# A change to a kernel

A Trainium2 kernel in raw Bass. Each change is traced through the code before it is run; then its result is given, and at the end why.

## The inputs

From the reference program:

~~~python
D_MODEL = 1024
BATCH = 1
SEQ = 256
DEPTH = 1
CHUNK = 64
N_MEM = 256
EPS = 1e-6
NEG_INF = -1e30
N_NORMS = 6
BRANCH_DIM = D_MODEL // 2
N_BRANCH = 3
HEAD_DIM = 64
A_Q_HEADS = BRANCH_DIM // HEAD_DIM
A_KV_HEADS = 2
A_GROUP = A_Q_HEADS // A_KV_HEADS
A_Q_DIM = A_Q_HEADS * HEAD_DIM
A_KV_DIM = A_KV_HEADS * HEAD_DIM
WINDOW = 128
WINDOW_CHUNKS = WINDOW // CHUNK
ATT_BLOCK = 128
SGU_CHUNK = 128
SGU_GROUPS = 4
SGU_DIM = BRANCH_DIM
SGU_GROUP_DIM = SGU_DIM // SGU_GROUPS
POOL_WINDOWS = (2, 4, 8, 16)
POOL_GROUPS = 4
POOL_DIM = BRANCH_DIM
POOL_GROUP_DIM = POOL_DIM // POOL_GROUPS
IN_SIZES = (A_Q_DIM, A_KV_DIM, A_KV_DIM, SGU_DIM, SGU_DIM, POOL_DIM, N_BRANCH * D_MODEL)
IN_DIM = A_Q_DIM + 2 * A_KV_DIM + 2 * SGU_DIM + POOL_DIM + N_BRANCH * D_MODEL
MEM_HEADS = 4
MEM_HEAD_DIM = 128
MEM_DIM = MEM_HEADS * MEM_HEAD_DIM
D_FF = 4 * D_MODEL
DEPTH_2 = 2
N_A = DEPTH_2 // 2
N_B = DEPTH_2 - N_A
N_HEADS = D_MODEL // HEAD_DIM
N_META = 16
BLOCK = 128
CONV_WIDTH = 3
def setup_inputs(seed=0):
    out = dict(first_inputs(seed))
    for name, value in second_inputs(seed + 1).items():
        if name != "x":
            out[name + "_2"] = value
    return out
def setup_inputs(seed=0):
    import zlib
    import numpy as np
    out = dict(_drawn_inputs(seed))
    spreads = {}
    factors = {'attn_sinks': 8.0,
     'norm_mix_g_2': 5.196,
     'norm_ffn_g_2': 4.959,
     'ffn_conv_b_2': 8.0,
     'rw_w1_2': 8.0,
     'rw_w2_2': 8.0,
     'rw_a0_2': 4.356,
     'rw_a1_2': 4.645,
     'rw_a2_2': 4.725,
     'rw_lnx_g_2': 64.0,
     'rw_lnx_b_2': 64.0,
     'kv_norm_g_2': 26.658,
     'final_norm_g_2': 8.082}
    for name, (base, spread) in spreads.items():
        noise = np.random.default_rng([zlib.crc32(name.encode()), seed]).standard_normal(out[name].shape)
        drawn = base * np.exp(spread * noise) if base else spread * noise
        out[name] = __import__('jax').numpy.asarray(drawn.astype(out[name].dtype))
    for name, factor in factors.items():
        out[name] = (out[name] * factor).astype(out[name].dtype)
    return out
~~~

## The kernel

This version passes the check below. Parts that the changes do not touch are left out, as marked.

~~~python
from contextlib import ExitStack
from dataclasses import dataclass
import numpy as np
import concourse.bass as bass
from concourse import mybir
ALU = mybir.AluOpType
ACT = mybir.ActivationFunctionType
F32 = mybir.dt.float32
AX_X = mybir.AxisListType.X
P = 128
D = 1024
KT = D // P
S = 256
META = 16
L = S + META
RING = 8
BLK = 8 * P
# ... lines 18 to 21 left out
N_QKV, N_SU, N_SV, N_PC, N_GATE = 6, 4, 4, 4, 24
# ... lines 23 to 26 left out
STREAM = [("in", N_IN), ("branch", 12), ("out", 8), ("mem_kv", 8), ("mem_q", 4), ("mem_o", 4),
# ... lines 28 to 38 left out
COLS = {}
_n = 0
for _name, _count in [("g_norm", 48), ("g_mem", 8), ("g_sgu", 4), ("pool_scale", 4), ("mix_g", 16),
# ... lines 42 to 44 left out
    COLS[_name] = _n
    _n += _count
N_COLS = _n
# ... lines 48 to 90 left out
        self.eng, self.sem, self.n, self.loop = eng, sem, 0, None
# ... lines 92 to 102 left out
        self.sem, self.names, self.next = sem, names.split(), 0
# ... lines 104 to 107 left out
    def wait(self, eng, name, it=None):
# ... lines 109 to 112 left out
        self.sem, self.at, n = sem, {}, 0
# ... lines 114 to 116 left out
    def wait(self, eng, name, n=1):
# ... lines 118 to 160 left out
def program(nc, stream, x_t, mem_t, meta_t, cols_d, consts_d, sinks_d, ws_t, b_sp, w_pool,
            w1_d, a1_d, g1_d, w2_d, a2_d, g2_d, out_t):
    with ExitStack() as ctx:
        def sem(name):
            return ctx.enter_context(nc.semaphore(name))
        ring = ctx.enter_context(nc.sbuf_tensor("ring", [P, RING, BLK], F32))
        consts = ctx.enter_context(nc.sbuf_tensor("consts", [P, CONSTS.shape[1]], F32))
        cols = ctx.enter_context(nc.sbuf_tensor("cols", [P, N_COLS], F32))
# ... lines 169 to 171 left out
        width = (212863 // 4) - (RING * BLK + CONSTS.shape[1] + N_COLS + KT * L + 64 + L) - 16
        width -= width % 8
        arena = ctx.enter_context(nc.sbuf_tensor("arena", [P, width], F32))
        ps = ctx.enter_context(nc.psum_tensor("ps", [P, 8, 512], F32))
# ... lines 176 to 178 left out
        def col(name, k, rows=P):
            return cols[0:rows, COLS[name] + k:COLS[name] + k + 1]
        def col_wide(name, k, n, t):
            a = COLS[name] + k
            return cols[:, a:a + n].unsqueeze(2).to_broadcast([P, n, t])
        def over(a, n):
            return a.unsqueeze(1).to_broadcast([P, n, a.shape[1]])
        ident = const("ident")
        xr = res[:, :, META:L]
        one = Space(arena, width)
        eps_c = small[:, 0:1]
        gn_eps_c = small[:, 1:2]
        one_c = small[:, 2:3]
        sink_sb = small[:, 8:16]
        h = one.take(KT, S)
        qkv = one.take(N_QKV, S)
        su, sv = one.take(4, S), one.take(4, S)
        pcp = one.take(4, L)
        gates_at = one.at
        gates = one.take(24, S)
        sc1, sc0 = one.take(8, 2 * P), one.take(8, P)
        pt1, pt0 = one.take(2, 8, P), one.take(8, P)
        act_up = arena[:, one.at - 24 * S - 16 * P - 8 * P - 16 * P - 8 * P:one.at][:, 0:FF * S].rearrange(
            "p (a b) -> p a b", a=FF)
        vtok = one.take(2, P)
        svt = one.take(2, 512)
        lora_at = one.at
        ya, yb, yc = one.take(4, S), one.take(4, S), one.take(4, S)
        merged = one.take(KT, S)
        memn = one.take(KT, S)
        sq_at = one.at
        sq = one.take(KT, S)
        y1_at = one.at
        y1 = arena[:, one.at:one.at + KT * S].rearrange("p (a b) -> p a b", a=KT)
        win_a, win_b = one.take(4, L), one.take(4, L)
        keys_at = one.at
        memk, memv = one.take(4, S), one.take(2, 512)
        qm = one.take(4, S)
        om = su
        rs2 = qm[:, 0, :]
        HALVES = [slice(0, P), slice(P, S)]
        UH = 6
        ARMS = [6 * i + u for i in range(4) for u in (2, 1, 0, 5, 4, 3)]
        wst, wpl = one.take(4, P), one.take(4, P)
        bsp = one.take(512)
        tmp_at = one.at
        tmp = one.take(4, S)
        msc = sc1
        mpt = pt1
        hu = arena[:, lora_at:lora_at + KT * S].rearrange("p (a b) -> p a b", a=KT)
        act_up4 = arena[:, gates_at:gates_at + FF * S].rearrange("p (k b t) -> p k b t", k=FF // 2, b=2)
        sums_at, free_at = 2048, gates_at + FF * S
        assert sums_at + 4096 <= gates_at
        XSUM = {"down": [arena[:, a:a + 2048].rearrange("p (k t) -> p k t", k=FF // 2)
                         for a in (sums_at, sums_at + 2048, free_at)]}
# ... lines 234 to 240 stand in the diff
        init_done = sem("init_done")
        x_scaled, mem_added = sem("x_scaled"), sem("mem_squares_added")
        ld_cols, ld_rest = sem("ld_cols"), sem("ld_rest")
        ev = {}
        for name in ("qfirst", "qkvs", "gate", "branch", "out", "mem_k", "mem_v", "mem_q", "up", "down"):
            ev[name] = sem("ev_" + name)
        sqd, summed, rooted, normed = sem("squared"), sem("summed"), sem("rooted"), sem("normed")
        at_s, at_m, at_p, at_n = sem("at_scores"), sem("at_max"), sem("at_exp"), sem("at_norm")
        at_t, at_tc = sem("at_turned"), sem("at_turned_copied")
        gates_up = sem("gates_up")
        arms_pe = Steps(sem("arms_pe"), "sgu_turned:1 pool_out:1 sgu_out:2 att_out:2")
        arms_dve = Steps(sem("arms_dve"), "sgu_normed:1 sgu_turned_copied:1 yb_done:1 ya_done:2")
        pl_w, pl_y = sem("pooled"), sem("yc_done")
        mm_s, mm_m, mm_p, mm_n, mm_t, mm_tc, mm_o, mm_y = [sem("mem_" + s) for s in (
            "scores", "max", "exp", "norm", "turned", "turned_copied", "out", "done")]
        yg_done, res_up = sem("y_scaled"), sem("res_updated")
        tail_act = Steps(sem("tail_act"), "out:16 hm:12 mem_v:1 ym_sq0:2 ym_scaled0:1 ym_sq1a:1 hf0:8 ym_sq1:1 ym_scaled1:1 hf1:8 hf_sq:2")
        tail_dve = Steps(sem("tail_dve"), "out_added:1 res_out:4 hm_added:1 mem_turned:2 mem_done:1 "
                                          "ym_taken01:2 ym_added0:1 ym_taken2:1 res_ym0:2 ym_taken3:1 ym_added1:1 "
                                          "res_ym1:2 hf_added:1")
        tail_pe = Steps(sem("tail_pe"), "queries:4 ym_ready:2 hf_summed:1")
        sq_part, norm_part = sem("squared_slices"), sem("normed_slices")
        halves, normed0, up_sq = sem("half_blocks_used"), sem("mem_normed"), sem("up_squared")
        merged_done = sem("merged_done")
        stored = sem("stored")
        NORM = {n: i + 1 for i, n in enumerate(
            ["mem", "in", "sgu", "out", "hm", "ym", "hf", "yf",
             "r1", "f1", "kv", "f2", "fin"])}
        T2 = L // 2
        K0 = META - 4
        L2 = L - K0
        def tokens(name):
            return slice(K0 if name in ("sb_q", "sb_o", "ffb_up", "ffb_down", "ffb") else 0, L)
        def compact(buf):
            n = buf.shape[1]
            return buf.rearrange("p n t -> p (n t)")[:, 0:n * L2].rearrange("p (n t) -> p n t", n=n)
        ORDER = (1, 6, 7, 4, 5, 2, 3)
        SPLIT = {1: (0, 0), 6: (0, 1), 7: (1, 0), 4: (1, 1), 5: (2, 0), 2: (2, 1), 3: (3, 0)}
        WIDE = {7: (0, 0), 5: (0, 1), 4: (1, 0), 3: (1, 1), 1: (2, 0), 6: (2, 1), 2: (2, 2)}
        WIDE_UP = {7: (0, 0), 5: (0, 1), 4: (0, 2), 3: (0, 3), 6: (1, 0), 2: (1, 1), 1: (2, 0)}
        TIGHT = {7: (0, 0), 5: (0, 1), 4: (0, 2), 3: (0, 3), 6: (1, 0), 2: (1, 1), 1: (1, 2)}
        GATES = 12
        SEVEN, n_pairs, n_groups, n_sums = {}, 0, 0, 0
        for name, y, sums in (("gate", Seven(FIRST["in"] + 18, P, [4], (0, 2), TIGHT, 0, GATES, 0, True), 1),
                              ("upq", Seven(FIRST["up"], P, [4], (3, 0), WIDE_UP, UH // 2, FF // 2, -UH, True), 1),
                              ("down", Seven(FIRST["down"], P, [4] * 4, (4, 0), SPLIT, 0, 4, 0, True), 4),
                              ("rw_o", Seven(FIRST["rw_o"], T2, [4], (0, 4), SPLIT, 1, 4, GB, True), 1),
                              ("ffa_up", Seven(FIRST["ffa_up"], T2, [4], (0, 4), WIDE, 1, F2, GB, True, 2), 1),
                              ("ffa_down", Seven(FIRST["ffa_down"], T2, [4, 4, 3], (4, 0), SPLIT, 0, 4, 0, True), 6),
                              ("sb_k", Seven(FIRST["sb_k"], T2, [4], (4, 0), WIDE, 1, 4, GB, True), 1),
                              ("sb_v", Seven(FIRST["sb_v"], T2, [4], (4, 0), WIDE, 0, 4, GB, False), 0),
                              ("sb_q", Seven(FIRST["sb_q"], L2 // 2, [4], (4, 0), WIDE, 0, 4, GB, False), 1),
                              ("sb_o", Seven(FIRST["sb_o"], L2 // 2, [4], (0, 4), SPLIT, 1, 4, GB, True), 1),
                              ("ffb_up", Seven(FIRST["ffb_up"], L2 // 2, [4], (0, 4), WIDE, 1, F2, GB, True, 2), 1),
                              ("ffb_down", Seven(FIRST["ffb_down"], L2 // 2, [4, 4, 3], (4, 0), SPLIT, 0, 4, 0, True), 6)):
# ... lines 296 to 302 left out
        def w_quarters(b):
            lower, upper = [ring[:, x % RING, :].rearrange("p (k c m) -> p k c m", k=4, c=2) for x in (b, b + 1)]
# ... lines 305 to 307 left out
        def arrived(eng, b, it=None):
            v = 16 * (b // RING + 1)
            eng.wait_ge(landed[b % RING], v if it is None else it * 16 + v)
# ... lines 311 to 331 left out
        xm = [two.take(KT, L) for _ in range(3)]
# ... lines 333 to 341 left out
        gram = [two.take(KT, 2, 2 * CH) for _ in range(NC)]
        low = [two.take(KT, 2, CH) for _ in range(2)]
        uv = [two.take(KT, 2, CH) for _ in range(2)]
        akv = [two.take(KT, CH) for _ in range(2)]
        rhs_ = two.take(KT, CH)
        states = [two.take(KT, CH) for _ in range(2)]
        tmt = [two.take(KT, CH) for _ in range(NC)]
        two.at = lw_at
        tm = [two.take(KT, CH) for _ in range(2)]
        ysb = [two.take(KT, CH) for _ in range(2)]
# ... lines 352 to 358 left out
        kT, vT, qT, oT = [three.take(KT, L) for _ in range(4)]
# ... lines 360 to 396 left out
        XSUM["gate"] = [merged.rearrange("p n t -> p (n t)")[:, 512 * n:512 * (n + 1)].rearrange(
# ... lines 398 to 412 left out
        zs, ll, ee = [[four.take(2, ZW) for _ in range(n)] for n in (2, 2, 3)]
# ... lines 414 to 468 left out
        def second_sync(sp):
            for i in range(4):
                sp.wait_ge(final, i + 1)
                sp.dma_start(out_t[:, 2 * i:2 * i + 2, :], hf[:, 2 * i:2 * i + 2, META:L]).then_inc(stored, 16)
            sp.wait_ge(stored, 16 * 4)
        def second_tensor(pe, mm, tiles, total):
            def squares_at(i):
                if i < 3:
                    pe.wait_ge(sq_part, i + 1)
                else:
                    pe.wait_ge(sqd, 5)
# ... lines 480 to 501 left out
            for i in range(4):
                pe.wait_ge(mix_part, i + 1)
                for n in range(4):
# ... lines 505 to 507 left out
                    for k in (2 * i, 2 * i + 1):
                        last = mm(gps(n), ring[:, b % RING, k * P:(k + 1) * P], xm[0][:, k, :], k == 0, k == KT - 1)
# ... lines 510 to 585 left out
            def first_outputs(j, part, freed, g0, slices):
# ... lines 587 to 589 left out
                for k in range(KT):
                    if j == 0:
                        pe.wait_ge(gated, g0 + k // slices + 1)
                    last = mm(ps[:, j, part], ring[:, b % RING, k * P:(k + 1) * P], bb[:, k, part],
# ... lines 594 to 613 left out
            def ffn(name, i, before):
# ... lines 615 to 617 left out
                for m in range(F2):
# ... lines 619 to 623 left out
                    for s in (2 * m, 2 * m + 1):
# ... lines 625 to 630 left out
                        for k in range(KT):
# ... lines 632 to 634 left out
                            last = mm(gps(3 + 4 * (s % 2), L - at.start), ring[:, b % RING, k * P:(k + 1) * P],
# ... lines 636 to 664 left out
        def seven_products(pe, mm, name, second=None, only=None, within=None):
# ... lines 666 to 728 left out
        def seven_vector(dve, tt, name, quads, then=None, ready=1):
# ... lines 730 to 733 left out
            for at, (_, i, g) in enumerate(work):
# ... lines 735 to 971 left out
        def keep_busy(pe, mm, n):
            for _ in range(n):
# ... lines 974 to 1029 left out
        def second_scalar(act, link, f, root):
            cp = nc.scalar.copy
            for i in range(4):
                act.wait_ge(res_up, i + 1)
                f(xm[0][:, 2 * i:2 * i + 2, :], res[:, 2 * i:2 * i + 2, :], ACT.Square).then_inc(
                    sq_part if i < 3 else sqd, 1)
# ... lines 1036 to 1063 left out
            for n in range(KT):
# ... lines 1065 to 1070 left out
                last = f(xx[:, n, :], k2[:, n, :], ACT.Square, scale=col("k_k", n))
# ... lines 1072 to 1103 left out
        def residual_scalar(act, f, name, gain, seven):
            for j in range(KT):
# ... lines 1106 to 1109 left out
                f(sqb[:, j, at], res[:, j, at], ACT.Square).then_inc(res_sq, 1)
                f(hf[:, j, at], res[:, j, at], ACT.Copy, scale=col(gain[0], gain[1] + j)).then_inc(res_scaled, 1)
        def ffn_scalar(act, f, root, name, layer, which):
            root(4, L - tokens(name).start, which=which)
            uu, cu = uu_of[name], cu_of[name]
            wc = COLS["conv_w"] + layer * 3 * 2 * F2 + 2 * 2 * F2
            bc = COLS["conv_b"] + layer * 2 * F2
            m0 = layer * (2 + F2)
            for m in range(F2):
                if m % 2:
                    keep_first_product(act, name + "_up", m)
                for s in (2 * m, 2 * m + 1):
                    act.wait_ge(ev[name + "_up"], GB + s + 1)
                    act.wait_ge(ffm, m0 + m + 1)
                    f(cu[:, s % 4, :], uu[:, s % 4, :], ACT.Identity, scale=cols[:, wc + s:wc + s + 1],
                      bias=cols[:, bc + s:bc + s + 1]).then_inc(ffc, 1)
                act.wait_ge(conv_done, layer * 2 * F2 + 2 * m + 1)
                f(cu[:, (2 * m) % 4, :], cu[:, (2 * m) % 4, :], ACT.Silu).then_inc(ffs, 1)
        def chunk_scalar(act):
# ... lines 1129 to 1163 left out
            def squared_a(i):
                y_pe.wait(act, "centred_a", i + 1)
                f(y_sq[:, 2 * i:2 * i + 2, PART_A], ps[:, BANK_A[i], 0:2 * TA].rearrange("p (n t) -> p n t", n=2),
                  ACT.Square).then_inc(y_act.sem, 1)
# ... lines 1168 to 1185 left out
            f(y_sq[:, :, PART_B], ps[:, 0, :].rearrange("p (n t) -> p n t", n=KT), ACT.Square).then_inc(y_act.sem, 1)
# ... lines 1187 to 1409 left out
        def ffn_vector(dve, link, tt, stt, name, layer, quads_scaled):
# ... lines 1411 to 1413 left out
            wc = COLS["conv_w"] + layer * 3 * 2 * F2
            dve.sem_inc(ffm, 2)
            up, down = name + "_up", name + "_down"
            for m in range(F2):
# ... lines 1418 to 1427 left out
                for s in (2 * m, 2 * m + 1):
                    dve.wait_ge(ffc, layer * 2 * F2 + s + 1)
                    for back, tap in ((1, 1), (2, 0)):
                        at = wc + tap * 2 * F2 + s
                        c = cu[:, s % 4, back:width]
                        ins = stt(out=c, in0=uu[:, s % 4, 0:width - back], scalar=cols[:, at:at + 1], in1=c, op0=ALU.mult,
# ... lines 1434 to 1541 left out
            grow_u(4, 2)
            grow_u(3, 32)
            grow_y(4, 4)
            lower(2)
            grow_u(4, 4)
            grow_y(4, 8)
            gain(2)
            grow_u(4, 8)
            grow_y(4, 16)
            recall(3)
            grow_u(4, 16)
            lower(3)
            grow_y(4, 32)
            gain(3)
            grow_u(4, 32)
            gate_a(0)
            gate_a(1)
            recall(4)
            gate_a(2)
            gate_a(3)
            lower(4)
            variance("a", 7, PART_A, TA)
            inverse("a", PART_A)
        def stick_vector(dve, t, tt, stt, ts, cpv):
            b, c, e = t % 2, (t - 1) % 2, ee[t % 3]
            if t < KT:
                z = ps[:, 2 * b:2 * b + 2, 0:ZW]
                dve.wait_ge(k_z, t + 1)
                if t >= 2:
                    dve.wait_ge(k_w, t - 1)
                for i in range(3):
                    q0 = Q0[i] - i * P
                    at = slice(ZC[i], ZC[i] + KW[i] - q0)
                    stt(out=zs[b][:, :, at], in0=z[:, :, at], scalar=0.125, in1=over(const("strict_neg")[:, q0:KW[i]], 2),
                        op0=ALU.mult, op1=ALU.add)
                for i in range(2):
                    at = slice(ZC[i] + KW[i] - (Q0[i] - i * P), ZC[i + 1])
                    last = ts(zs[b][:, :, at], z[:, :, at], 0.125, None, ALU.mult)
                last.then_inc(k_zr, 1)
                dve.wait_ge(k_zr, t + 1)
                ts(ll[b], zs[b], 0.0, None, ALU.max).then_inc(k_l1, 1)
                dve.wait_ge(k_vt, t + 1)
                if t >= 2:
                    dve.wait_ge(k_o, t - 1)
                cpv(vk2[:, b], ps[:, 7, 0:3 * P].rearrange("p (a b) -> p a b", a=3)).then_inc(k_vk, 1)
            if t >= 2:
                dve.wait_ge(k_o, t - 1)
                cpv(compact(oT)[:, t - 2, :], ps[:, 6, 0:L2]).then_inc(k_od, 1)
            if 1 <= t <= KT:
                dve.wait_ge(k_sfx, t)
                tt(zs[c], zs[c], ps[:, 4:6, 0:ZW], ALU.add).then_inc(k_arg, 1)
            if t < KT:
                dve.wait_ge(k_ln, t + 1)
                dve.wait_ge(k_l1, t + 1)
                stt(out=ll[b], in0=ll[b], scalar=-1.0, in1=e, op0=ALU.mult, op1=ALU.subtract).then_inc(k_l, 1)
# ... lines 1597 to 1604 stand in the diff
                with sp.Fori(0, turns) as i:
                    for b in range(b0, b0 + RING):
                        sp.wait_ge(used, i * RING + (b - RING + 1))
                        sp.dma_start(ring[:, b % RING, :], stream[bass.ds(i * RING + b, 1)].rearrange(
                            "o p c -> p (o c)")).then_inc(landed[b % RING], 16)
                for b in range(b0 + turns * RING, b1):
                    sp.wait_ge(used, b - RING + 1)
                    sp.dma_start(ring[:, b % RING, :], stream[b]).then_inc(landed[b % RING], 16)
            def in_pairs(name):
                y = SEVEN[name]
                per = len(y.groups)
                for i in range(4):
                    for g in range(per):
                        for r in range(2):
                            b = y.block(i, g) + r
                            sp.wait_ge(used, b - RING + 1)
                            sp.dma_start(ring[:, b % RING, :], stream[y.first + per * (2 * i + r) + g]
                                         ).then_inc(landed[b % RING], 16)
            b0 = RING
            for name in ("down", "ffa_down", "ffb_down"):
                in_order(b0, FIRST[name])
                in_pairs(name)
                b0 = SEVEN[name].block(4)
            assert b0 == N_BLOCKS
            second_sync(sp)
        @block.tensor
        def _(pe):
            def mm(out, lhs, rhs, start=True, stop=True):
                return nc.tensor.matmul(out, lhs, rhs, start=start, stop=stop)
            def tiles(name, b0, n, rhs, t, j0=0, norm=None, bank0=0, after=None):
                e = ev[name]
                def body(s, it=None):
                    b, j = b0 + s, j0 + s
                    arrived(pe, b, it)
                    pe.wait_ge(e, j + 1 if it is None else it * RING + (j + 1))
                    for k in range(KT):
                        if callable(norm) and s == 0:
                            norm(k)
                        elif norm and s == 0:
                            slice_done(norm_part, normed, norm, k)
                        last = mm(ps[:, bank0 + j % GB, 0:t], ring[:, b % RING, k * P:(k + 1) * P], rhs[:, k, :],
                                  k == 0, k == KT - 1)
                    last.then_inc(used, 1)
                turns = n // RING if n >= 2 * RING else 0
                head = n - turns * RING
                for s in range(head):
                    body(s)
                    if s == 0 and after:
                        after()
                if turns:
                    with pe.Fori(0, turns) as it:
                        for s in range(head, head + RING):
                            body(s, it)
            def slice_done(part, whole, which, k):
                if k in (0, 2, 4):
                    pe.wait_ge(part, 3 * which[0] + k // 2 + 1)
                elif k == 6:
                    pe.wait_ge(whole, which[1])
            def total(bank, src, n, t, which, matrix="mean", squares=None):
                for k in range(n):
                    if squares:
# ... lines 1666 to 1671 stand in the diff
            pe.wait_ge(sqd, 1)
            pe.wait_ge(ld_c, 16)
            total(0, sq, KT, S, "in")
            tiles("qfirst", FIRST["in"] + 1, 3, hu, S, j0=1, bank0=4)
            pe.wait_ge(rooted, 1)
            tiles("qkvs", FIRST["in"] + 4, 14, h, S, norm=(0, 1))
            pe.wait_ge(ev["qfirst"], GB + 4)
            pe.wait_ge(mem_added, 1)
            pe.wait_ge(ld_rest, 32)
            pe.wait_ge(ev["qkvs"], GB + 11)
            mm(ps[:, 2, 0:S], const("mean"), y1[:, 0, :]).then_inc(summed, 1)
            for t in range(4):
                for kv in range(2):
                    r = slice(64 * kv, 64 * kv + 64)
                    last = mm(ps[:, 4 + 2 * kv + t // 2, (t % 2) * 256:(t % 2) * 256 + 256],
                              qkv[r, t, P:S], qkv[r, 4, :])
            last.then_inc(at_s, 1)
            pe.wait_ge(ev["qkvs"], GB + 14)
            for i in range(4):
                if i == 1:
                    pe.wait_ge(rooted, 2)
                seven_products(pe, mm, "gate", only=i)
            pe.wait_ge(at_m, 1)
            for t in range(4):
                for kv in range(2):
                    r = slice(64 * kv, 64 * kv + 64)
                    last = mm(ps[:, 4 + kv, t * P:(t + 1) * P], qkv[r, t, 0:P], qkv[r, 4, 0:P])
            last.then_inc(at_s, 1)
            pe.wait_ge(sqd, 3)
            total(6, tmp, 4, S, "sgu")
            for c in range(2):
                last = nc.tensor.transpose(ps[:, 7, c * P:(c + 1) * P], qkv[:, 5, c * P:(c + 1) * P], ident)
            last.then_inc(at_t, 1)
            for i in range(4, GATES):
                seven_products(pe, mm, "gate", only=i)
            pe.wait_ge(at_n, 1)
            pe.wait_ge(at_m, 2)
            pe.wait_ge(rooted, 3)
            pe.wait_ge(at_tc, 1)
            for c in range(2):
                for e in range(8):
                    last = nc.tensor.transpose(ps[:, 4 + 2 * c + e // 4, (e % 4) * P:(e % 4 + 1) * P],
                                               sc1[:, e, c * P:(c + 1) * P], ident)
            last.then_inc(at_t, 1)
            pe.wait_ge(ev["gate"], 2 * GATES)
            arms_dve.wait(pe, "sgu_normed")
            for c in range(2):
                for g in range(4):
                    last = nc.tensor.transpose(ps[:, c, g * P:(g + 1) * P], sv[:, g, c * P:(c + 1) * P], ident)
            last.then_inc(arms_pe.sem, 1)
            pe.wait_ge(pl_w, 1)
            pe.wait_ge(ld_s, 16 * 5)
            for g in range(4):
                last = mm(ps[:, 2 + g // 2, (g % 2) * S:(g % 2 + 1) * S], wpl[:, g, :], pcp[:, g, META:L])
            last.then_inc(arms_pe.sem, 1)
# ... lines 1727 to 1732 left out
            pe.wait_ge(init_done, 2)
# ... lines 1734 to 1750 left out
            for at, u in enumerate(ARMS):
# ... lines 1752 to 1756 left out
                src = (ya, yb, yc)[u % 3]
                for k in range(4):
                    kk = (u % 2) * 4 + k
                    last = mm(ps[:, at % GB, 0:S], ring[:, b % RING, kk * P:(kk + 1) * P], src[:, k, :],
# ... lines 1761 to 1769 left out
            tiles("out", FIRST["out"], 8, merged, S,
# ... lines 1771 to 1775 left out
            mm(ps[:, 0, 0:S], const("mean"), sq[:, 0, :], True, False)
            tail_act.wait(pe, "out", 15)
            mm(ps[:, 0, 0:S], const("mean"), sq[:, 7, :], False, True).then_inc(summed, 1)
# ... lines 1779 to 1781 left out
            for j in range(4):
                b = FIRST["mem_q"] + j
                arrived(pe, b)
                for k in range(KT):
                    if j == 0:
                        tail_act.wait(pe, "hm", 3 * (k // 2) + k % 2 + 1)
                    last = mm(ps[:, j, 0:S], ring[:, b % RING, k * P:(k + 1) * P], h[:, k, :], k == 0, k == KT - 1)
                last.then_inc(tail_pe.sem, 1)
                if j == 1:
                    pe.wait_ge(ev["mem_k"], GB + 1)
                    tail_dve.wait(pe, "hm_added")
                    mm(ps[:, 4, 0:S], const("mean"), sq[:, 0, :], True, False)
                    mm(ps[:, 4, 0:S], const("mean"), sq[:, 1, :], False, True).then_inc(summed, 1)
            def mem_values(j):
                b = FIRST["mem_kv"] + 4 + j
                arrived(pe, b)
                for c in range(2):
                    for k in range(KT):
                        last = mm(ps[:, c, j * P:(j + 1) * P], memn[:, k, c * P:(c + 1) * P],
                                  ring[:, b % RING, k * P:(k + 1) * P], k == 0, k == KT - 1)
# ... lines 1802 to 1831 left out
            def mem_out(hh, j0, j1):
                for j in range(j0, j1):
# ... lines 1834 to 1836 left out
                    for k in range(4):
                        kk = (j % 2) * 4 + k
                        last = mm(ps[:, (2 if hh else 6) + j // 4, (j % 4) * P:(j % 4 + 1) * P],
                                  ring[:, b % RING, kk * P:(kk + 1) * P], om[:, k, HALVES[hh]], k == 0, k == 3)
# ... lines 1841 to 1844 left out
            def total_ym(hh):
                tail_dve.wait(pe, ("ym_added0", "ym_added1")[hh])
                for k in range(4):
                    last = mm(ps[:, 6 + hh, 0:P], const("mean"), sq[:, k, HALVES[hh]], k == 0, k == 3)
                last.then_inc(summed, 1)
            def up_half(j, hh):
                b = FIRST["up"] + j
                if hh == 0:
                    arrived(pe, b)
                for k in range(KT):
                    if j == 0:
                        tail_act.wait(pe, ("hf0", "hf1")[hh], k + 1)
                    last = mm(ps[:, j, HALVES[hh]], ring[:, b % RING, k * P:(k + 1) * P], h[:, k, HALVES[hh]],
                              k == 0, k == KT - 1)
                if hh:
                    last.then_inc(used, 1)
            pe.wait_ge(mm_y, 1)
            mem_out(0, 0, 8)
            tail_dve.wait(pe, "mem_done")
            mem_out(1, 0, 4)
            total_ym(0)
            mem_out(1, 4, 8)
            up_half(0, 0)
            up_half(1, 0)
            tail_dve.wait(pe, "ym_taken3")
            total_ym(1)
            for j in range(2, UH):
                up_half(j, 0)
            for j in range(UH):
                up_half(j, 1)
            def total_hf():
                pe.wait_ge(rooted, 7)
                tail_dve.wait(pe, "hf_added")
                mm(ps[:, 7, 0:S], const("mean"), sq[:, 0, :], True, False)
                mm(ps[:, 7, 0:S], const("mean"), sq[:, 1, :], False, True).then_inc(tail_pe.sem, 1)
            pe.sem_inc(ev["up"], GB)
            pe.wait_ge(ev["up"], GB + 3)
            def fourth():
                pe.wait_ge(ev["up"], GB + UH)
                total_hf()
            seven_products(pe, mm, "upq", fourth)
            pe.wait_ge(ev["upq"], FF - UH - 2)
            def total_yf(tiles_of):
                for k in tiles_of:
                    if k < 7:
                        pe.wait_ge(y1_sq, max(k + 1, 6))
                    else:
                        pe.wait_ge(sqd, 4)
                    last = mm(ps[:, 6, 0:S], const("mean"), sq[:, k, :], k == 0, k == KT - 1)
                return last
            for i in range(4):
                seven_products(pe, mm, "down", lambda: pe.wait_ge(ev["upq"], FF - UH), only=i,
                               within=(lambda: total_yf(range(6))) if i == 3 else None)
            total_yf(range(6, 8)).then_inc(summed, 1)
            for _ in range(8):
                mm(ps[:, 7, L:512], const("ones"), consts[:, 0:512 - L])
            second_tensor(pe, mm, tiles, total)
        @block.scalar
        def _(act):
            link = Chain(act, act_chain)
            f = nc.scalar.activation
# ... lines 1906 to 1915 stand in the diff
            act.dma_start(consts[:, 3 * P:], consts_d[:, 3 * P:]).then_inc(ld_rest, 16)
            act.dma_start(xr, x_t).then_inc(ld_rest, 16)
            for dst, src in ((sink_sb, sinks_d), (wst, ws_t), (wpl, w_pool), (bsp, b_sp.to_broadcast([P, 512])),
                             (res[:, :, 0:META], meta_t)):
                act.dma_start(dst, src).then_inc(ld_s, 16)
            b = FIRST["in"]
            for j in range(4, 18):
                if j == 10:
                    act.wait_ge(ld_m, 16)
                    f(y1, memn, ACT.Square).then_inc(sqd, 1)
                act.wait_ge(used, b + j + 1)
                src = ps[:, j % GB, 0:S]
                if j < 6:
                    f(qkv[:, j, :], src, ACT.Copy).then_inc(ev["qkvs"], 1)
                elif j < 14:
                    f((su if j < 10 else sv)[:, (j - 6) % 4, :], src, ACT.Gelu_apprx_tanh).then_inc(ev["qkvs"], 1)
                else:
                    f(pcp[:, j - 14, META:L], src, ACT.Copy).then_inc(ev["qkvs"], 1)
            act.wait_ge(normed, 1)
            act.wait_ge(ev["qfirst"], GB + 4)
            root(2, S, which=2)
            def gate_up(i):
                act.wait_ge(ev["gate"], 2 * (i + 1))
                f(gates[:, 2 * i:2 * i + 2, :].rearrange("p a (b t) -> p (a b) t", b=2), QUADS["gate"][i % 2][:, 4:8, :],
                  ACT.Sigmoid).then_inc(gates_up, 1)
            keep_first_product(act, "gate", 0)
            for i in range(1, 4):
                keep_first_product(act, "gate", i)
                gate_up(i - 1)
            act.wait_ge(at_m, 1)
            for e in range(8):
                link(f(sc1[:, e, :], sc1[:, e, :], ACT.Exp, bias=small[:, 16 + e:17 + e],
                       accum_out=small[:, 24 + e:25 + e]))
            f(small[:, 32:40], small[:, 32:40], ACT.Exp).then_inc(at_p, 1)
            keep_first_product(act, "gate", 4)
            gate_up(3)
            act.wait_ge(at_m, 2)
            for e in range(8):
                link(f(sc0[:, e, :], sc0[:, e, :], ACT.Exp, bias=small[:, 40 + e:41 + e],
                       accum_out=small[:, 48 + e:49 + e]))
            f(small[:, 56:64], small[:, 56:64], ACT.Exp).then_inc(at_p, 1)
            root(6, S, scale=2.0, which=3)
            for i in range(5, GATES):
                keep_first_product(act, "gate", i)
                gate_up(i - 1)
            gate_up(GATES - 1)
            act.wait_ge(ld_rest, 32)
            act.wait_ge(at_t, 2)
            for c in range(2):
                for q in range(2):
                    last = nc.scalar.copy(pt1[:, c, 4 * q:4 * q + 4, :], ps[:, 4 + 2 * c + q, :])
            last.then_inc(at_tc, 1)
            arms_pe.wait(act, "pool_out")
            for g in range(4):
                last = f(yc[:, g, :], ps[:, 2 + g // 2, (g % 2) * S:(g % 2 + 1) * S], ACT.Copy,
# ... lines 1971 to 1976 left out
            def squares_of_y(j0, j1):
                for j in range(j0, j1):
# ... lines 1979 to 1981 left out
                    f(sq[:, j, :], y1[:, j, :], ACT.Square).then_inc(y1_sq if j < 7 else sqd, 1)
            def scaled_y(j0, j1):
                for j in range(j0, j1):
                    last = f(y1[:, j, :], y1[:, j, :], ACT.Copy, scale=col("g_norm", 40 + j))
                last.then_inc(yg_done, 1)
            def square(dst, src):
                f(dst, src, ACT.Square).then_inc(tail_act.sem, 1)
            for j in range(KT):
                act.wait_ge(ev["out"], GB + j + 1)
                square(sq[:, j, :], y1[:, j, :])
                tail_act.wait(act, "out", 2 * j + 1)
                f(y1[:, j, :], y1[:, j, :], ACT.Copy, scale=col("g_norm", 8 + j)).then_inc(tail_act.sem, 1)
# ... lines 1994 to 1999 left out
            for i in range(4):
                tail_dve.wait(act, "res_out", i + 1)
                for k in (2 * i, 2 * i + 1):
                    f(h[:, k, :], xr[:, k, :], ACT.Copy, scale=col("g_norm", 16 + k)).then_inc(tail_act.sem, 1)
                square(sq[:, 2 * i:2 * i + 2, :], xr[:, 2 * i:2 * i + 2, :])
# ... lines 2005 to 2019 left out
            def square_ym(hh, g):
                tail_dve.wait(act, *(("ym_taken01", 1), ("ym_taken01", 2), ("ym_taken2", 1), ("ym_taken3", 1))[2 * hh + g])
                square(sq[:, 4 * g:4 * g + 4, HALVES[hh]], y1[:, 4 * g:4 * g + 4, HALVES[hh]])
            def scale_ym(hh):
                tail_act.wait(act, *(("ym_sq0", 2), ("ym_sq1", 1))[hh])
                for j in range(KT):
                    last = f(y1[:, j, HALVES[hh]], y1[:, j, HALVES[hh]], ACT.Copy, scale=col("g_norm", 24 + j))
                last.then_inc(tail_act.sem, 1)
            def root_ym(hh):
                act.wait_ge(summed, 6 + hh)
                f(rs[:, HALVES[hh]], ps[:, 6 + hh, 0:P], ACT.Sqrt, bias=eps_c).then_inc(rooted, 1)
            def scaled_hf(hh):
                for k in range(KT):
                    tail_dve.wait(act, ("res_ym0", "res_ym1")[hh], k // 4 + 1)
                    f(h[:, k, HALVES[hh]], xr[:, k, HALVES[hh]], ACT.Copy,
                      scale=col("g_norm", 32 + k)).then_inc(tail_act.sem, 1)
            square_ym(0, 0)
            square_ym(0, 1)
            scale_ym(0)
            root_ym(0)
            square_ym(1, 0)
            scaled_hf(0)
            square_ym(1, 1)
            scale_ym(1)
            root_ym(1)
            scaled_hf(1)
            for g in range(2):
                square(sq[:, 4 * g:4 * g + 4, :], xr[:, 4 * g:4 * g + 4, :])
            load_lora(act)
            b = FIRST["up"]
            for s in range(UH):
                act.wait_ge(used, b + s + 1)
                act.wait_ge(up_sq, s + 1)
                f(tmp[:, s % 4, :], ps[:, s, 0:S], ACT.Relu).then_inc(ev["up"], 1)
            act.wait_ge(up_sq, GB + UH)
            for i in range(UH // 2, FF // 2):
                keep_first_product(act, "upq", i)
            squares_of_y(0, 6)
            act.wait_ge(y1_sq, 6)
            scaled_y(0, 6)
            squares_of_y(6, 8)
            root(6, S, which=8)
            act.wait_ge(sqd, 4)
            act.wait_ge(y1_sq, 7)
            scaled_y(6, 8)
            second_scalar(act, link, f, root)
        @block.vector
        def _(dve):
            link = Chain(dve, dve_chain)
            v = nc.vector
            tt, stt, ts = v.tensor_tensor, v.scalar_tensor_tensor, v.tensor_scalar
            def inverse_root(which, t):
                dve.wait_ge(rooted, which)
                link(v.reciprocal(rs[:, 0:t], rs[:, 0:t]))
            def residual_yf():
                inverse_root(8, S)
                for i in range(4):
                    c = slice(2 * i, 2 * i + 2)
# ... lines 2078 to 2091 stand in the diff
                c = slice(2 * i, 2 * i + 2)
                tt(h[:, c, :], hu[:, c, :], over(rs[:, 0:S], 2), ALU.mult).then_inc(norm_part if i < 3 else normed, 1)
            for j in range(4):
                dve.wait_ge(used, FIRST["in"] + j + 1)
                tt(qkv[:, j, :], ps[:, 4 + j, 0:S], rs[:, 0:S], ALU.mult).then_inc(ev["qfirst"], 1)
            dve.wait_ge(normed, 1)
            x_sums(link, tt, "gate")
            weight_sums(dve, tt, "gate", 0, 0)
            weight_sums(dve, tt, "gate", 1, 0)
            def gate_quads(i):
                y = SEVEN["gate"]
                q = QUADS["gate"][i % 2]
                p1, u2, uv, quarters = q[:, 0, :], q[:, 1, :], q[:, 2:4, :], q[:, 4:8, :]
                two = lambda p: product_at(y, i, p, 2).rearrange("p (a t) -> p a t", a=2)
                dve.wait_ge(used, y.block(i + 1))
                dve.wait_ge(p1_kept, y.pair(i) + 1)
                link(tt(u2, p1, product_at(y, i, 6), ALU.add))
                if i >= 2:
                    dve.wait_ge(gates_up, i - 1)
                tt(quarters[:, 2, :], p1, product_at(y, i, 2), ALU.add)
                link(tt(uv, two(7), over(u2, 2), ALU.add))
                tt(quarters[:, 0:4:3, :], uv, two(4), ALU.add)
                tt(quarters[:, 1, :], uv[:, 0, :], product_at(y, i, 5), ALU.add).then_inc(ev["gate"], 2)
                if i + 2 < GATES:
                    weight_sums(dve, tt, "gate", i + 2, 0)
            dve.wait_ge(ld_s, 16 * 5)
            v.memset(wst[64:P, :, 0:64], 0.0)
            link(v.memset(pcp[:, :, 0:META], 0.0))
            dve.wait_ge(ld_m, 16)
            dve.wait_ge(sqd, 2)
            link(tt(memn, memn, col_wide("g_mem", 0, KT, S), ALU.mult))
            inverse_root(2, S)
            tt(memn, memn, over(rs[:, 0:S], KT), ALU.mult).then_inc(normed0, 1)
            v.memset(win_a[:, :, 0:META], 0.0)
            v.memset(win_b[:, :, 0:META], 0.0).then_inc(init_done, 1)
            dve.wait_ge(ld_rest, 32)
            for r in range(2):
                nk, sc, mask = (2 * P, sc1, "att1") if r == 0 else (P, sc0, "att0")
                m = small[:, 16 + 24 * r:24 + 24 * r]
                ex = small[:, 32 + 24 * r:40 + 24 * r]
                dve.wait_ge(at_s, r + 1)
                per = 512 // nk
                for q in range(8 // per):
                    ins = stt(out=sc[:, per * q:per * q + per, :],
                              in0=ps[:, 4 + q, :].rearrange("p (a b) -> p a b", a=per), scalar=0.125,
                              in1=over(const(mask), per), op0=ALU.mult, op1=ALU.add)
                    link(ins)
                link(v.tensor_reduce(m, sc, AX_X, ALU.max))
                link(tt(m, m, sink_sb, ALU.max))
                link(tt(ex, sink_sb, m, ALU.subtract))
                ts(m, m, -1.0, None, ALU.mult).then_inc(at_m, 1)
                if r == 0:
                    dve.wait_ge(ev["qkvs"], GB + 10)
                    tt(tmp, sv, sv, ALU.mult).then_inc(sqd, 1)
                    link(tt(sv, sv, col_wide("g_sgu", 0, 4, S), ALU.mult))
# ... lines 2147 to 2174 left out
            for at, c in enumerate((1, 0)):
                arms_pe.wait(dve, "att_out", at + 1)
                v.tensor_copy(ya[:, :, c * P:(c + 1) * P],
                              ps[:, 6 + c, :].rearrange("p (a b) -> p a b", a=4)).then_inc(arms_dve.sem, 1)
            for at, u in enumerate(ARMS):
# ... lines 2180 to 2185 left out
                if br == 2:
                    tt(merged[:, n, :], g, src, ALU.mult).then_inc(ev["branch"], 1)
                else:
                    tt(tmp[:, br, :], g, src, ALU.mult).then_inc(ev["branch"], 1)
                    dve.wait_ge(ev["branch"], GB + at + 1)
                    ins = tt(merged[:, n, :], merged[:, n, :], tmp[:, br, :], ALU.add)
# ... lines 2192 to 2199 left out
            for j in range(KT):
                dve.wait_ge(used, FIRST["out"] + j + 1)
                v.tensor_copy(y1[:, j, :], ps[:, j % GB, 0:S]).then_inc(ev["out"], 1)
                if j >= 2:
                    tail_act.wait(dve, "out", 2 * j - 1)
                    ins = tt(sq[:, 0, :], sq[:, 0, :], sq[:, j - 1, :], ALU.add)
# ... lines 2206 to 2216 left out
            link(tt(sq[:, 0:2, :], sq[:, 0:2, :], sq[:, 2:4, :], ALU.add))
            link(tt(sq[:, 0:2, :], sq[:, 0:2, :], sq[:, 4:6, :], ALU.add))
            tt(sq[:, 0:2, :], sq[:, 0:2, :], sq[:, 6:8, :], ALU.add).then_inc(tail_dve.sem, 1)
# ... lines 2220 to 2250 left out
            def add_ym(hh):
                tail_act.wait(dve, *(("ym_sq0", 2), ("ym_sq1", 1))[hh])
                tt(sq[:, 0:4, HALVES[hh]], sq[:, 0:4, HALVES[hh]], sq[:, 4:8, HALVES[hh]],
# ... lines 2254 to 2275 left out
            link(tt(sq[:, 0:4, :], sq[:, 0:4, :], sq[:, 4:8, :], ALU.add))
            tt(sq[:, 0:2, :], sq[:, 0:2, :], sq[:, 2:4, :], ALU.add).then_inc(tail_dve.sem, 1)
# ... lines 2278 to 2327 left out
        def _(pool):
            link = Chain(pool, pool_chain)
            g = nc.gpsimd
            pool.wait_ge(sqd, 2)
# ... lines 2332 to 2338 left out
            pool.wait_ge(init_done, 2)
# ... lines 2340 to 2358 left out
            gain = cols[:, COLS["mix_g"]:COLS["mix_g"] + KT]
            for n, which in enumerate((1, 4)):
                at = COLS["rw_mix"] + 8 * which
                back, now = small[:, 16 + 16 * n:24 + 16 * n], small[:, 24 + 16 * n:32 + 16 * n]
                link(g.tensor_tensor(back, gain, cols[:, at:at + KT], ALU.mult))
# ... lines 2364 to 2389 left out
def kernel(**a):
# ... lines 2391 to 2415 left out
    stream = np.concatenate([parts[name] for name, _ in STREAM])
    cw, cb = both(a["ffn_conv_w_2"]), both(a["ffn_conv_b_2"])
    cols = np.concatenate(columns(
        a["g_norm"], a["g_mem"], a["g_sgu"], a["pool_scale"], a["norm_mix_g_2"], a["norm_ffn_g_2"],
# ... lines 2420 to 2423 left out
    ins = {
        "stream": stream, "x_t": feature_tiles(a["x"][0]), "mem_t": feature_tiles(a["mem"][0]),
        "meta_t": feature_tiles(a["meta_tokens_2"]), "cols": np.ascontiguousarray(cols),
# ... lines 2427 to 2441 left out
~~~

## The check

Each version is built for the chip and then run in the instruction-level simulator with its race detector on. The run must end, and the outputs must be finite and agree with the reference within bounds. A version can fail by a data race, a semaphore race, a deadlock, NaN or inf, wrong values, a read of memory that it has not written, or a refusal by the build. The simulator fills memory that was never written with NaN and refuses most reads of bytes that still belong to an earlier tile. The race detector takes semaphore waits and drains, with what follows from them, as order. Queue order serves between TensorE's matmuls and transposes, except in the row-tile case below; on another engine it does not order a compute instruction's write after an earlier compute instruction's read, whatever the distance. It also counts as data races, when nothing orders them, two engines on one PSUM bank and 32-partition quadrant, reads included; two matmuls from different row tiles of one tiling mode into one bank and quadrant; and two Pool instructions in which different Q7 cores both read or both write the same 16 partitions, the cores being counted from each operand's start partition. A wait on an engine's compute instruction covers its earlier compute instructions. Most reads of SBUF or PSUM bytes last written under another tensor's name are refused, padding included.

## Change 1, to the kernel above

~~~diff
--- before.py
+++ after.py
@@ -234,7 +234,8 @@
         WSUM = {"down": [arena[:, a:a + 2048].rearrange("p (n k m) -> p n k m", n=4, k=4)
                          for a in (free_at + 2048, keys_at)]}
         QUADS = {"down": [arena[:, 512 * i:512 * (i + 1)].rearrange("p (n t) -> p n t", n=4) for i in range(2)]}
-        ld_c, ld_x, ld_m, ld_s = sem("ld_consts"), sem("ld_x"), sem("ld_mem"), sem("ld_small")
+        ld_c, ld_m, ld_s = sem("ld_consts"), sem("ld_mem"), sem("ld_small")
+        ld_x, ld_gains = [sem(f"ld_x{i}") for i in range(4)], sem("ld_gains")
         landed = [sem(f"landed{i}") for i in range(RING)]
         used = sem("blocks_used")
         act_chain, dve_chain, pool_chain = sem("act_chain"), sem("dve_chain"), sem("pool_chain")
@@ -1597,8 +1598,12 @@
         block = ctx.enter_context(nc.Block())
         @block.sync
         def _(sp):
-            sp.dma_start(cols[:], cols_d).then_inc(ld_cols, 16)
-            for b in range(RING):
+            gains = COLS["g_norm"] + 8
+            sp.dma_start(cols[:, 0:gains], cols_d[:, 0:gains]).then_inc(ld_gains, 16)
+            sp.dma_start(ring[:, 0, :], stream[0]).then_inc(landed[0], 16)
+            sp.dma_start(merged[:, 6:8, :], x_t[:, 6:8, :]).then_inc(ld_x[3], 16)
+            sp.dma_start(cols[:, gains:], cols_d[:, gains:]).then_inc(ld_cols, 16)
+            for b in range(1, RING):
                 sp.dma_start(ring[:, b, :], stream[b]).then_inc(landed[b], 16)
             def in_order(b0, b1):
                 turns = (b1 - b0) // RING
@@ -1666,6 +1671,9 @@
                         slice_done(sq_part, sqd, squares, k)
                     last = mm(ps[:, bank, 0:t], const(matrix), src[:, k, :], k == 0, k == n - 1)
                 last.then_inc(summed, 1)
+            pe.wait_ge(init_done, 1)
+            for _ in range(5):
+                mm(ps[:, 0, 0:S], ya[:, 0, 0:P], ya[:, 0, :])
             pe.sem_inc(ev["qfirst"], GB)
             pe.sem_inc(ev["qkvs"], GB)
             tiles("qfirst", FIRST["in"], 1, hu, S, bank0=4, norm=lambda k: pe.wait_ge(x_scaled, k // 2 + 1))
@@ -1906,10 +1914,13 @@
             def root(bank, t, scale=1.0, which=0):
                 act.wait_ge(summed, which)
                 f(rs[:, 0:t], ps[:, bank, 0:t], ACT.Sqrt, bias=eps_c, scale=scale).then_inc(rooted, 1)
-            act.dma_start(merged, x_t).then_inc(ld_x, 16)
+            for i in range(3):
+                act.dma_start(merged[:, 2 * i:2 * i + 2, :], x_t[:, 2 * i:2 * i + 2, :]).then_inc(ld_x[i], 16)
             act.dma_start(consts[:, 0:3 * P], consts_d[:, 0:3 * P]).then_inc(ld_c, 16)
-            act.wait_ge(ld_x, 16)
-            f(sq, merged, ACT.Square).then_inc(sqd, 1)
+            for i in range(4):
+                act.wait_ge(ld_x[i], 16)
+                ins = f(sq[:, 2 * i:2 * i + 2, :], merged[:, 2 * i:2 * i + 2, :], ACT.Square)
+            ins.then_inc(sqd, 1)
             act.wait_ge(init_done, 1)
             root(0, S, which=1)
             act.dma_start(memn, mem_t).then_inc(ld_m, 16)
@@ -2078,14 +2089,16 @@
                     dve.wait_ge(yg_done, 1 + i // 3)
                     link(tt(y1[:, c, :], y1[:, c, :], over(rs[:, 0:S], 2), ALU.mult))
                     tt(xr[:, c, :], xr[:, c, :], y1[:, c, :], ALU.add).then_inc(res_up, 1)
+            v.memset(ya[:, 0, :], 1.0)
             v.memset(small[:, 0:1], EPS)
             v.memset(small[:, 1:2], GN_EPS)
             v.memset(small[:, 2:3], 1.0).then_inc(init_done, 1)
-            dve.wait_ge(ld_x, 16)
-            dve.wait_ge(ld_cols, 16)
+            dve.wait_ge(ld_gains, 16)
             for i in range(4):
                 c = slice(2 * i, 2 * i + 2)
+                dve.wait_ge(ld_x[i], 16)
                 tt(hu[:, c, :], merged[:, c, :], col_wide("g_norm", 2 * i, 2, S), ALU.mult).then_inc(x_scaled, 1)
+            dve.wait_ge(ld_cols, 16)
             inverse_root(1, S)
             dve.wait_ge(x_scaled, 4)
             for i in range(4):
~~~

### Trace

**Step 1. The diff, hunk by hunk.**
- Hunk 1: `ld_x` becomes four semaphores, and `ld_gains` is new, so four more semaphores.
- Hunk 2 (SP): `cols` is loaded in two parts, columns 0:gains on `ld_gains` and the rest on `ld_cols`. Ring block 0 goes early, and `merged[:, 6:8, :]` goes on `ld_x[3]`. The loop then loads blocks 1 to 7.
- Hunk 3 (PE): a wait on `init_done` 1, then five matmuls from `ya[:, 0, :]` into PSUM bank 0.
- Hunk 4 (ACT): three loads of `merged` slices on `ld_x[0..2]`, and the square becomes four activations with one `sqd` increment.
- Hunk 5 (DVE): a memset of `ya[:, 0, :]`. The `ld_x` wait moves into the loop, `ld_gains` guards the gains, and the `ld_cols` wait moves below the loop.

**Step 2. Are the split loads complete and counted correctly?** ACT loads slices 0:2, 2:4 and 4:6 for i = 0, 1, 2, and SP loads 6:8. Together they cover all 8 slices once. Each semaphore receives one DMA with an increment of 16, and each wait is for 16. No two DMAs in flight share a semaphore, so a partial count cannot satisfy a wait. Ring blocks: block 0 on `landed[0]`, then 1 to 7, one increment of 16 each. `arrived` wants 16*(0//8+1)=16 for block 0, so this is unchanged.

**Step 3. Are the gains present when they are read?** `COLS["g_norm"]` is 0, since it is the first entry, so `gains` is 8. The DVE loop reads `col_wide("g_norm", 2 * i, 2, S)`, which is columns 0:2, 2:4, 4:6 and 6:8. All lie below 8 and follow `dve.wait_ge(ld_gains, 16)`. Columns from 8 up are read by DVE first at `col_wide("g_mem", ...)`, after `dve.wait_ge(ld_cols, 16)`. ACT reads `g_norm` 8+j only after `ev["out"]`, which DVE increments long after that wait. Pool reads of `cols` shown come after `pool.wait_ge(init_done, 2)`, whose increment follows the DVE wait. The omitted Pool lines before it are not judged.

**Step 4. Is the square in four parts covered by one increment?** For i = 0..3 ACT waits on `ld_x[i]`, then writes `sq[:, 2i:2i+2, :]`. The fourth carries `ins.then_inc(sqd, 1)`, and a wait on an engine's compute instruction covers its earlier compute instructions. `pe.wait_ge(sqd, 1)` therefore sees all eight slices. The total of `sqd` stays 1 at this point.

**Step 5. Are the warm-up matmuls legal?** `lhs` is `ya[:, 0, 0:P]`, [128,128]. `rhs` is `ya[:, 0, :]`, [128,256]. The output is 256 fp32 in bank 0, within one 2 KiB bank. start and stop default to True, and the later `total(0, sq, KT, S, "in")` starts with k == 0, so it overwrites the ones. The next bank 0 writer is also PE, and queue order serves. ACT reads bank 0 in `root(0, S, which=1)` after `summed` 1, which is incremented after these matmuls.

**Step 6. Is `ya` written before PE reads it?** DVE issues `v.memset(ya[:, 0, :], 1.0)`, then three memsets of `small`, the last with `.then_inc(init_done, 1)`. PE waits for `init_done` 1, which covers the earlier memset. The read after write is ordered, and no NaN arises.

**Step 7. Who else owns those bytes?** `lora_at = one.at` stands directly before `ya, yb, yc = one.take(4, S), ...`. So `ya[:, 0, :]` is arena columns `lora_at` to `lora_at`+256. The alias `hu = arena[:, lora_at:lora_at + KT * S]` begins at the same column, and `hu[:, 0, :]` is exactly the same 256 columns. The question is whether the write of `hu` waits for the five matmuls.

DVE runs: memsets, `init_done` +1, `wait_ge(ld_gains, 16)`, then for i = 0 `wait_ge(ld_x[0], 16)` and `tt(hu[:, 0:2, :], merged[:, 0:2, :], ...)`. `ld_gains` is raised by SP's first DMA and `ld_x[0]` by ACT's first DMA. Neither DMA waits for anything, and certainly not for PE. PE raises nothing after the warm-up before `sem_inc(ev["qfirst"], GB)`, and DVE does not wait on that here.

So PE reads `ya[:, 0, :]` after `init_done` 1, and DVE overwrites the same bytes after the same increment plus two DMAs. No wait links the two. The matmul reads and the `tt` write are unordered. The Trainium skill's overview says the engines run in parallel and synchronize only through semaphores, so likely timing of the DMA latency gives no order.

**Step 8. Does the race alter numbers?** The warm-up result in bank 0 is thrown away, so whichever bytes it reads, the outputs stay the same. The i = 1..3 writes touch `hu[:, 2:8, :]`, disjoint from the read bytes. The detector does not look at values, so the pair at i = 0 remains a conflict.

**Step 9. Remaining places.** The later `tiles("qfirst", ...)` reads `hu[:, k, :]` after `x_scaled` k//2+1, so the true data is ordered. `merged` is read by DVE and ACT after each slice's own semaphore. No wait forms a cycle: PE now waits on `init_done`, which DVE raises with no prior wait.

**Step 10. Forecast.** The loads, counts and gains close. An open pair is PE's warm-up reads of `ya[:, 0, :]` against DVE's `tt` into `hu[:, 0:2, :]`, the same arena bytes with no semaphore path between them. It stands unordered on every schedule, so the race detector should report a data race near the start of the run.

Verdict before the run: it fails with a data race (chance of passing: 4 in 100).

### Result

The version failed with a data race.

~~~text
RaceCondition: Single-core race (core 0)
WRITE(arena) without proper synchronization with prior op READ(arena) which is PE instruction #5, but this WRITE is only synchronized with PE instructions through #0.
Prior Instruction I-528 :  PE Matmult out=[dt.float32@ps_set:[[4096, 128], [1, 256]]] in=[dt.float32@arena_set+20288:[[38376, 128], [1, 256]], dt.float32@arena_set+20288:[[38376, 128], [1, 128]]] start_tensor_calc=True stop_tensor_calc=True tile_size=(128, 128) tile_position=(0, 0) 
Current Instruction I-9717 : DVE TensorTensor wait:S[ld_x0]>=16 out=[dt.float32@arena_set+20288:[[38376, 128], [1, 512]]] in=[dt.float32@arena_set+23360:[[38376, 128], [1, 512]], dt.float32@cols_set:[[568, 128], [1, 2], [0, 256]]] op=AluOpType.mult  update:S[x_scaled]++1
~~~

## Trying a fix

Step 7 found it: the READ at arena 20288 is the warm-up Matmult on `ya[:, 0, :]`, and the WRITE is DVE's `tt` into `hu[:, 0:2, :]`. Warm-up data must lie outside `hu` (20288 to 22336); `yc`, at 22336 to 23360, does and needs no wait.

~~~diff
--- before.py
+++ after.py
@@ -1674,5 +1674,5 @@
             pe.wait_ge(init_done, 1)
             for _ in range(5):
-                mm(ps[:, 0, 0:S], ya[:, 0, 0:P], ya[:, 0, :])
+                mm(ps[:, 0, 0:S], yc[:, 0, 0:P], yc[:, 0, :])
             pe.sem_inc(ev["qfirst"], GB)
             pe.sem_inc(ev["qkvs"], GB)
@@ -2090,5 +2090,5 @@
                     link(tt(y1[:, c, :], y1[:, c, :], over(rs[:, 0:S], 2), ALU.mult))
                     tt(xr[:, c, :], xr[:, c, :], y1[:, c, :], ALU.add).then_inc(res_up, 1)
-            v.memset(ya[:, 0, :], 1.0)
+            v.memset(yc[:, 0, :], 1.0)
             v.memset(small[:, 0:1], EPS)
             v.memset(small[:, 1:2], GN_EPS)
~~~

`hu` ends where `yc` begins, and `merged` begins at 23360, so neither touches the new operand. The printed write of `yc` follows `arms_pe.wait(act, "pool_out")`, which covers the warm-up. A left-out alias over `yc` is the remaining risk, but DVE's `gate` sums follow `rooted` 1 and Pool starts after `sqd` 2, both behind the warm-up matmuls. No count or space total changes. Chance of passing: 92 in 100.

The patched version passed the check.

The pass confirms that warm-up reads of `yc[:, 0, :]` conflict with no writer in the simulator; the patched version was not run on a chip. The patch cures the fault: the borrowed bytes lie past `hu`, so no wait is added and all five matmuls and the split loads stay. A DVE wait before the first `hu` write, on an increment that the last warm-up matmul carries, would also order the pair, but gives up their overlap. No run tested a hunk alone.

## Why change 1 failed

The deciding rule is the check's: semaphore waits and drains, with what follows from them, are order between engines, and discarded results are no exception. Before the change PE did not touch these bytes until `x_scaled` told it that DVE had written them, so the first write of `hu` had no earlier reader to wait for.

On a chip (not run) the outputs should not change. The products in bank 0 are never read, and `total(0, sq, KT, S, "in")` begins with start true, which the skill's PSUM page says overwrites. The `tt` into `hu` takes its inputs from `merged` and the gains, behind waits on `ld_x[0]` and `ld_gains`, and uses nothing of the warm-up, so its data is right. Only the checker objects.

The trace in hindsight. Step 7 decided it. Recounted: `gains` 8, four added semaphores, 16 per load, ring block 0 awaited at 16. The patched version keeps the split loads, the early gains and the single `sqd` increment, so its pass bears out steps 2 to 4 for the simulator. Step 3 left Pool's omitted lines before `init_done` 2 unjudged; the pass covers them there. Step 8's claim that values stay the same rests on the code, not on a run.

To carry over. When warm-up matmuls are added on a borrowed buffer, list every view over the same arena columns and find the wait that holds the next writer behind those reads, even if the product is discarded. A semaphore that releases the reader does not hold back the writer that raised it.
